# A change to a kernel

A Trainium2 kernel in Tile. Each change is traced through the code before it is run; then its result is given, and at the end why.

## The inputs

From the reference program:

~~~python
D_MODEL = 1024
BATCH = 1
SEQ = 1024
DEPTH = 1
ATT_HEADS = 8
ATT_HEAD_DIM = 64
ATT_WIDTH = ATT_HEADS * ATT_HEAD_DIM
ATT_PATTERNS = ((128, 1), (512, 4), (2048, 16))
ATT_BLOCK = 128
SSD_HEADS = 8
SSD_HEAD_DIM = 64
SSD_WIDTH = SSD_HEADS * SSD_HEAD_DIM
SSD_GROUPS = 2
SSD_STATE = 128
SSD_CHUNK = 128
SSD_CONV_CH = SSD_WIDTH + 2 * SSD_GROUPS * SSD_STATE
DT_MIN = 0.001
DT_MAX = 0.1
LRU_WIDTH = 512
LRU_BLOCKS = 8
LRU_BLOCK_W = LRU_WIDTH // LRU_BLOCKS
LRU_C = 8.0
CONV_WIDTH = 4
D_MIX = ATT_WIDTH + SSD_WIDTH + LRU_WIDTH
IN_COLS = 3 * ATT_WIDTH + SSD_WIDTH + SSD_CONV_CH + SSD_HEADS + 2 * LRU_WIDTH
D_FF = ((8 * D_MODEL + 3 * 256 - 1) // (3 * 256)) * 256
NORM_EPS = 1e-6
SSD_NORM_EPS = 1e-5
kernel_name = 'hybrid_dilated_attn_ssd_rglru_block'
~~~

The reference program's inputs, by name, type and shape:

~~~text
x: float32 [1, 1024, 1024]
norm_mix: float32 [1, 1024]
w_in: float32 [1, 1024, 4104]
ssd_conv_w: float32 [1, 4, 1024]
ssd_conv_b: float32 [1, 1024]
ssd_dt_bias: float32 [1, 8]
ssd_a_log: float32 [1, 8]
ssd_d: float32 [1, 8]
ssd_norm: float32 [1, 512]
lru_conv_w: float32 [1, 4, 512]
lru_conv_b: float32 [1, 512]
lru_wa: float32 [1, 8, 64, 64]
lru_ba: float32 [1, 512]
lru_wx: float32 [1, 8, 64, 64]
lru_bx: float32 [1, 512]
lru_lambda: float32 [1, 512]
w_out: float32 [1, 1536, 1024]
norm_ffn: float32 [1, 1024]
w_gate: float32 [1, 1024, 2816]
w_up: float32 [1, 1024, 2816]
w_down: float32 [1, 2816, 1024]
norm_final: float32 [1024]
~~~

## The kernel

This version passes the check below.

~~~python
from contextlib import ExitStack
import concourse.bass as bass
import concourse.tile as tile
from concourse import mybir
from concourse._compat import with_exitstack
F32 = mybir.dt.float32
F32R = mybir.dt.float32r
AF = mybir.ActivationFunctionType
ALU = mybir.AluOpType
AX = mybir.AxisListType
PSUM = bass.MemoryType.PSUM
DRAM = bass.MemoryType.DRAM
P = 128
S = 1024
H2 = 512
KD = 8
NH = 8
NFF = 22
PC = {}
_o = 0
for _n, _w in (("g_mix", 8), ("g_ffn", 8), ("g_fin", 8), ("scw", 32), ("scb", 8), ("lcw", 16), ("lcb", 4),
               ("lba", 4), ("lbx", 4), ("lam", 4), ("snorm", 4), ("dskip", 4), ("dtb", 8), ("alog", 8)):
    PC[_n] = (_o, _w)
    _o += _w
NPC = _o
@with_exitstack
def tile_hybrid_block(ctx: ExitStack, tc: tile.TileContext, xT, w_in, w_dt, w_out, w_gu, w_dn, lru_g, prm,
                      c_ident, c_tri, c_sel, c_last, c_alibi, outT, probe=None, stop=None):
    nc = tc.nc
    V, A, G, T = nc.vector, nc.scalar, nc.gpsimd, nc.tensor
    dma = nc.sync.dma_start
    const = ctx.enter_context(tc.tile_pool(name="const", bufs=1))
    hp = ctx.enter_context(tc.tile_pool(name="hp", bufs=16))
    ep = ctx.enter_context(tc.tile_pool(name="ep", bufs=4))
    wp = ctx.enter_context(tc.tile_pool(name="wp", bufs=2))
    sm = ctx.enter_context(tc.tile_pool(name="sm", bufs=2))
    dr = ctx.enter_context(tc.tile_pool(name="dr", bufs=1, space=DRAM))
    psm = ctx.enter_context(tc.tile_pool(name="psm", bufs=2, space=PSUM))
    pctx = ExitStack()
    ps2 = pctx.enter_context(tc.tile_pool(name="ps2", bufs=2, space=PSUM))
    ps1 = pctx.enter_context(tc.tile_pool(name="ps1", bufs=2, space=PSUM))
    def slot(pool, tag, dt=F32, bufs=None):
        return pool.tile([P, S], dt, name=tag, tag=tag, bufs=bufs)
    def ev():
        return slot(ep, "e")
    def f(ap):
        return ap.bitcast(F32)
    def sub(eng, out, a, b):
        eng.tensor_tensor(out=out, in0=a, in1=b, op=ALU.subtract)
    def mul(eng, out, a, b):
        eng.tensor_tensor(out=out, in0=a, in1=b, op=ALU.mult)
    def add(eng, out, a, b):
        eng.tensor_tensor(out=out, in0=a, in1=b, op=ALU.add)
    def act(out, in_, func, **kw):
        A.activation(out=out, in_=in_, func=func, **kw)
    def split(src, hi, lo, le=None):
        act(hi, src, AF.Copy)
        sub(le or V, lo, src, f(hi))
    wcount = [0]
    def wload(src, n=S):
        st = wp.tile([P, S], F32, name="wst", tag="wst", bufs=2)
        dma(out=st[:, :n], in_=src)
        hi = wp.tile([P, S], F32R, name="whi", tag="whi")
        lo = wp.tile([P, S], F32R, name="wlo", tag="wlo")
        wcount[0] += 1
        split(st[:, :n], hi[:, :n], lo[:, :n], G if wcount[0] % 3 == 0 else V)
        return hi, lo
    def proj_unit(ps, whi, wlo, ahi, alo, nk, half, first=True, last=True):
        sl = slice(half * H2, half * H2 + H2)
        n, tot = 0, 3 * nk
        for k in range(nk):
            ws = slice(k * P, k * P + P)
            for w, a in ((whi, ahi[k]), (whi, alo[k]), (wlo, ahi[k])):
                T.matmul(ps, lhsT=w[:, ws], rhs=a[:, sl], start=(first and n == 0), stop=(last and n == tot - 1))
                n += 1
    pr = const.tile([P, NPC], F32, name="pr")
    def pc(name, i=0, n=1, rows=slice(0, P)):
        o, w = PC[name]
        return pr[rows, o + i:o + i + n]
    ident = const.tile([P, P], F32, name="ident")
    tri = const.tile([P, P], F32, name="tri")
    elast = const.tile([P, P], F32, name="elast")
    ones = const.tile([P, P], F32, name="ones")
    rB = const.tile([P, S], F32, name="rB", tag="rB")
    V.memset(ones, 1.0)
    def rsqrt_small(out, sums, n, eps):
        w = out.shape[-1]
        v = sm.tile([P, 8], F32, name="rv", tag="rv")[:, :w]
        y = sm.tile([P, 8], F32, name="ry", tag="ry")[:, :w]
        V.tensor_scalar(out=v, in0=sums, scalar1=1.0 / n, scalar2=eps, op0=ALU.mult, op1=ALU.add)
        act(y, v, AF.Sqrt)
        V.reciprocal(out=out, in_=y)
        mul(V, y, out, out)
        mul(V, y, y, v)
        V.tensor_scalar(out=y, in0=y, scalar1=-0.5, scalar2=1.5, op0=ALU.mult, op1=ALU.add)
        mul(V, out, out, y)
    def rnorm(sums, out, n, eps, ps1, ps2):
        pn = ps1.tile([P, 8], F32, name="p1", tag="p1")
        for tb in range(8):
            T.matmul(pn[:, tb:tb + 1], lhsT=sums[:, tb * P:tb * P + P], rhs=ones[:, 0:1], start=True, stop=True)
        rn = sm.tile([P, 8], F32, name="rn", tag="rn")
        rsqrt_small(rn, pn, n, eps)
        pb = ps2.tile([P, S], F32, name="p2", tag="p2")
        for tb in range(8):
            rb = sm.tile([P, P], F32, name="rb", tag="rb")
            V.tensor_scalar(out=rb, in0=ones, scalar1=rn[:, tb:tb + 1], scalar2=None, op0=ALU.mult)
            T.matmul(pb[:, tb * P:tb * P + P], lhsT=rb, rhs=ident, start=True, stop=True)
        V.tensor_copy(out, pb)
    dma(out=pr, in_=prm)
    hhi, hlo = [], []
    with tc.tile_pool(name="np", bufs=2) as npool:
        ssum = [slot(npool, "ssum"), slot(npool, "ssum")]
        for k in range(KD):
            xt = slot(npool, "xt", bufs=4)
            dma(out=xt, in_=xT[k * P:k * P + P, :])
            if k == 0:
                dma(out=ident, in_=c_ident)
            hi, lo = slot(hp, "h", F32R), slot(hp, "h", F32R)
            act(hi, xt, AF.Copy, scale=pc("g_mix", k))
            V.scalar_tensor_tensor(out=lo, in0=xt, scalar=pc("g_mix", k), in1=f(hi), op0=ALU.mult, op1=ALU.subtract)
            hhi.append(hi)
            hlo.append(lo)
            if k < 2:
                act(ssum[k], xt, AF.Square)
            else:
                sq = slot(npool, "sq")
                act(sq, xt, AF.Square)
                add((V, G)[k % 2], ssum[k % 2], ssum[k % 2], sq)
        add(V, ssum[0], ssum[0], ssum[1])
        rnorm(ssum[0], rB, 1024.0, 1e-6, ps1, ps2)
    if probe:
        probe("rB", rB)
    dma(out=tri, in_=c_tri)
    dma(out=elast, in_=c_last)
    def in_proj(chunk, dst):
        whi, wlo = wload(w_in[chunk])
        for hf in range(2):
            ps = psm.tile([P, H2], F32, name="mm", tag="mm")
            proj_unit(ps, whi, wlo, hhi, hlo, KD, hf)
            sl = slice(hf * H2, hf * H2 + H2)
            mul(V, dst[:, sl], ps, rB[:, sl])
    def softplus_small(dst, x, shape, neg=False):
        t = [sm.tile(shape, F32, name=f"sp{i}", tag=f"sp{i}", bufs=1) for i in range(5)]
        y, d, w, w2, q = t
        act(y, x, AF.Abs)
        act(y, y, AF.Exp, scale=-1.0)
        V.tensor_scalar(out=d, in0=y, scalar1=2.0, scalar2=None, op0=ALU.add)
        V.reciprocal(out=d, in_=d)
        mul(V, w, y, d)
        mul(V, w2, w, w)
        V.tensor_scalar(out=q, in0=w2, scalar1=2.0 / 17.0, scalar2=2.0 / 15.0, op0=ALU.mult, op1=ALU.add)
        for c in (13.0, 11.0, 9.0, 7.0, 5.0, 3.0, 1.0):
            mul(V, q, q, w2)
            V.tensor_scalar(out=q, in0=q, scalar1=2.0 / c, scalar2=None, op0=ALU.add)
        mul(V, q, q, w)
        V.tensor_scalar(out=d, in0=x, scalar1=(-1.0 if neg else 1.0), scalar2=0.0, op0=ALU.mult, op1=ALU.max)
        add(V, dst, d, q)
    def conv(y, x, wname, bname, c):
        act(y, x, AF.Identity, scale=pc(wname, 4 * c + 3), bias=pc(bname, c))
        for k in range(3):
            d = 3 - k
            V.scalar_tensor_tensor(out=y[:, d:], in0=x[:, :S - d], scalar=pc(wname, 4 * c + k), in1=y[:, d:],
                                   op0=ALU.mult, op1=ALU.add)
    yspill = dr.tile([4, P, S], F32, name="yspill")
    qkv = dr.tile([12, P, S], F32, name="qkv")
    ssd_ctx = ExitStack()
    sp = ssd_ctx.enter_context(tc.tile_pool(name="sp", bufs=1))
    xs = sp.tile([P, 4, S], F32, name="xs")
    bct = sp.tile([P, 4, S], F32, name="bct")
    sel = sp.tile([40, NH * P], F32R, name="sel")
    acT = sp.tile([40, S], F32R, name="acT")
    selst = ev()
    dma(out=selst[:40, :], in_=c_sel)
    act(sel, selst[:40, :], AF.Copy)
    clam = const.tile([P, 4], F32, name="clam")
    softplus_small(clam, pc("lam", 0, 4), [P, 4], neg=True)
    V.tensor_scalar(out=clam, in0=clam, scalar1=-8.0, scalar2=None, op0=ALU.mult)
    with tc.tile_pool(name="lp", bufs=1) as lp:
        gst = ev()
        V.memset(gst, 0.0)
        gv = gst.rearrange("p (m c x) -> p m c x", m=2, c=4)
        for b in range(2):
            dma(out=gv[64 * b:64 * b + 64, :, :, 64 * b:64 * b + 64],
                in_=lru_g.rearrange("m (c b) k x -> b k m c x", b=2)[b])
        ghi, glo = slot(lp, "ghi", F32R), slot(lp, "glo", F32R)
        split(gst, ghi, glo)
        for c in range(4):
            xp = ev()
            in_proj(28 + c, xp)
            g = slot(lp, "g")
            in_proj(24 + c, g)
            xc = slot(lp, "xc", bufs=2)
            conv(xc, xp, "lcw", "lcb", c)
            xh, xl = slot(lp, "xh", F32R), slot(lp, "xl", F32R)
            split(xc, xh, xl)
            ri = []
            for m, bname in ((0, "lba"), (1, "lbx")):
                t = slot(lp, "ri", bufs=2)
                pg = ps2.tile([P, S], F32, name="p2", tag="p2")
                ws = slice((4 * m + c) * P, (4 * m + c) * P + P)
                for hf in range(2):
                    sl = slice(hf * H2, hf * H2 + H2)
                    for n, (w, a) in enumerate(((ghi, xh), (ghi, xl), (glo, xh))):
                        T.matmul(pg[:, sl], lhsT=w[:, ws], rhs=a[:, sl], start=(n == 0), stop=(n == 2))
                act(t, pg, AF.Sigmoid, bias=pc(bname, c))
                ri.append(t)
            r, i = ri
            a, a2 = slot(lp, "la"), slot(lp, "la2")
            act(a, r, AF.Exp, scale=clam[:, c:c + 1])
            act(r, r, AF.Tanh, scale=clam[:, c:c + 1])
            mul(G, i, i, xc)
            act(a2, a, AF.Square)
            V.scalar_tensor_tensor(out=a2, in0=a2, scalar=1.0, in1=r, op0=ALU.add, op1=ALU.mult)
            act(a2, a2, AF.Sqrt, scale=-1.0)
            mul(V, i, a2, i)
            V.tensor_tensor_scan(out=a2, data0=a, data1=i, initial=0.0, op0=ALU.mult, op1=ALU.add)
            act(g, g, AF.Gelu_apprx_tanh)
            mul(V, g, a2, g)
            dma(out=yspill[c], in_=g)
            if probe:
                probe(f"lru{c}", g)
    wd = ev()
    dma(out=wd[:, :64], in_=w_dt)
    wdt = const.tile([P, KD, 40], F32R, name="wdt")
    V.memset(f(wdt), 0.0)
    wdv = wd[:, :64].rearrange("p (k c) -> p k c", c=8)
    act(wdt[:, :, 0:8], wdv, AF.Copy)
    sub(V, wdt[:, :, 32:40], wdv, f(wdt[:, :, 0:8]))
    dtr = ev()[0:8, :]
    pd = ps2.tile([P, S], F32, name="p2", tag="p2")
    for hf in range(2):
        sl = slice(hf * H2, hf * H2 + H2)
        for k in range(KD):
            T.matmul(pd[0:40, sl], lhsT=wdt[:, k, :], rhs=hhi[k][:, sl], start=(k == 0), stop=(k == KD - 1))
            if k < KD - 1:
                T.matmul(pd[0:8, sl], lhsT=wdt[:, k + 1, 0:8], rhs=hlo[k + 1][:, sl], start=False, stop=False)
            if k == 0:
                T.matmul(pd[0:8, sl], lhsT=wdt[:, 0, 0:8], rhs=hlo[0][:, sl], start=False, stop=False)
    act(dtr, pd[32:40, :], AF.Copy)
    add(V, dtr, pd[0:8, :], dtr)
    mul(V, dtr, dtr, rB[0:8, :])
    pt = ps1.tile([P, 64], F32, name="p1", tag="p1")
    for c in range(8):
        T.transpose(pt[:, 8 * c:8 * c + 8], dtr[:, c * P:c * P + P], ident[0:8, 0:8])
    dt = const.tile([P, 8, NH], F32, name="dt")
    add(V, dt, pt.rearrange("p (c h) -> p c h", h=8), pc("dtb", 0, 8).unsqueeze(1).broadcast_to([P, 8, NH]))
    dtf = dt.rearrange("p c h -> p (c h)")
    softplus_small(dtf, dtf, [P, 64])
    ab = const.tile([P, 8], F32, name="ab")
    act(ab, pc("alog", 0, 8), AF.Exp)
    V.tensor_scalar(out=ab, in0=ab, scalar1=-1.0, scalar2=None, op0=ALU.mult)
    da = const.tile([P, 8, NH], F32, name="da")
    mul(V, da, dt, ab.unsqueeze(1).broadcast_to([P, 8, NH]))
    pa = ps1.tile([P, 64], F32, name="p1", tag="p1")
    T.matmul(pa, lhsT=tri, rhs=da.rearrange("p c h -> p (c h)"), start=True, stop=True)
    acs = const.tile([P, 8, NH], F32, name="acs")
    V.tensor_copy(acs.rearrange("p c h -> p (c h)"), pa)
    pl = ps1.tile([P, 64], F32, name="p1", tag="p1")
    T.matmul(pl, lhsT=elast, rhs=acs.rearrange("p c h -> p (c h)"), start=True, stop=True)
    dec = const.tile([P, 8, NH], F32, name="dec")
    cdec = const.tile([P, 8, NH], F32, name="cdec")
    act(cdec.rearrange("p c h -> p (c h)"), pl, AF.Exp)
    sub(V, dec, pl.rearrange("p (c h) -> p c h", h=8), acs)
    act(dec, dec, AF.Exp)
    pat = ps2.tile([P, S], F32, name="p2", tag="p2")
    for c in range(8):
        T.transpose(pat[0:8, c * P:c * P + P], acs[:, c, :], ident)
    V.memset(f(acT), 0.0)
    act(acT[0:8, :], pat[0:8, :], AF.Copy)
    sub(V, acT[32:40, :], pat[0:8, :], f(acT[0:8, :]))
    if probe:
        probe("dt", dt)
        probe("acs", acs)
    for c in (4, 5, 6, 7, 0, 1, 2, 3):
        xp = ev()
        in_proj(16 + c, xp)
        y = bct[:, c - 4, :] if c >= 4 else xs[:, c, :]
        conv(y, xp, "scw", "scb", c)
        act(y, y, AF.Silu)
    pctx.close()
    dsk = pc("dskip", 0, 4)
    wctx = ExitStack()
    wk = wctx.enter_context(tc.tile_pool(name="wk", bufs=2))
    psw = wctx.enter_context(tc.tile_pool(name="psw", bufs=1, space=PSUM))
    prevf, prevs = [None, None], [None, None]
    def ssd_front(c, g):
        cs = slice(c * P, c * P + P)
        hs = slice(4 * g, 4 * g + 4)
        bc = wk.tile([P, 2, 2, P], F32R, name="bc", tag="bc")
        split(bct[:, g::2, cs], bc[:, 0], bc[:, 1], G)
        pA = psw.tile([P, 512], F32, name="pA", tag="pA", bufs=2)
        for p in range(2):
            T.transpose(pA[:, p * P:p * P + P], xs[:, 2 * g + p, cs], ident)
        T.transpose(pA[:, 256:384], bct[:, g, cs], ident)
        for n, (w, a) in enumerate(((0, 0), (0, 1), (1, 0))):
            T.matmul(pA[:, 384:512], lhsT=bc[:, w, 0, :], rhs=bc[:, a, 1, :], start=(n == 0), stop=(n == 2))
        xd = wk.tile([P, 2, 4, 64], F32, name="xd", tag="xd")
        mul(V, xd[:, 0], pA[:, 0:256].rearrange("p (h d) -> p h d", h=4),
            dt[:, c, hs].unsqueeze(2).broadcast_to([P, 4, 64]))
        xds = wk.tile([P, 2, 4, 64], F32R, name="xds", tag="xds")
        split(xd[:, 0], xds[:, 0], xds[:, 1])
        gm = wk.tile([P, P], F32, name="gm", tag="gm")
        mul(V, gm, pA[:, 384:512], tri)
        xg = xs[:, 2 * g:2 * g + 2, cs]
        mul(G, xg, xg, dsk[:, 2 * g:2 * g + 2].unsqueeze(2).broadcast_to([P, 2, P]))
        prev = prevs[g]
        if c < 7:
            bt = wk.tile([P, 2, P], F32R, name="bt", tag="bt")
            split(pA[:, 256:384], bt[:, 0], bt[:, 1])
            mul(G, xd[:, 1], xd[:, 0], dec[:, c, hs].unsqueeze(2).broadcast_to([P, 4, 64]))
            xws = wk.tile([P, 2, 256], F32R, name="xws", tag="xws")
            split(xd[:, 1].rearrange("p h d -> p (h d)"), xws[:, 0], xws[:, 1], G)
            pS = psw.tile([P, 256], F32, name="pS", tag="pS")
            for n, (w, a) in enumerate(((0, 0), (0, 1), (1, 0))):
                T.matmul(pS, lhsT=bt[:, w], rhs=xws[:, a], start=(n == 0), stop=(n == 2))
            nf = wk.tile([P, 4, 64], F32, name="nf", tag="nf", bufs=4)
            psv = pS.rearrange("p (h d) -> p h d", h=4)
            if c > 0:
                mul(G, nf, prevf[g], cdec[:, c, hs].unsqueeze(2).broadcast_to([P, 4, 64]))
                add(V, nf, psv, nf)
            else:
                V.tensor_copy(nf, psv)
            prevf[g] = nf
            prevs[g] = wk.tile([P, 2, 256], F32R, name="prevs", tag="prevs", bufs=4)
            split(nf.rearrange("p h d -> p (h d)"), prevs[g][:, 0], prevs[g][:, 1], G)
        return bc, xds, gm, prev
    def ssd_back(c, g, bc, xds, gm, prev):
        cs = slice(c * P, c * P + P)
        pB = psw.tile([P, 4, P], F32, name="pB", tag="pB")
        for e in range(4):
            h = 4 * g + e
            T.matmul(pB[:, e, :], lhsT=sel[:, h * P:h * P + P], rhs=acT[:, cs], start=True, stop=True)
        mt = wk.tile([P, 4, P], F32, name="mt", tag="mt")
        for e in range(4):
            V.tensor_scalar(out=mt[:, e, :], in0=pB[:, e, :], scalar1=acs[:, c, 4 * g + e:4 * g + e + 1],
                            scalar2=0.0, op0=ALU.subtract, op1=ALU.min)
        xg = xs[:, 2 * g:2 * g + 2, cs]
        if c > 0:
            yx = wk.tile([P, 2, 2, P], F32, name="yx", tag="yx")
            for e in range(2):
                es = slice(64 * e, 64 * e + 64)
                act(yx[es, 1], pB[es].rearrange("p (a e) i -> p a e i", e=2)[:, :, e, :], AF.Exp)
            pO = psw.tile([P, 2, P], F32, name="pO", tag="pO")
            for p in range(2):
                ws = slice(p * P, p * P + P)
                for n, (w, a) in enumerate(((0, 0), (0, 1), (1, 0))):
                    T.matmul(pO[:, p, :], lhsT=prev[:, w, ws], rhs=bc[:, a, 1, :], start=(n == 0), stop=(n == 2))
            mul(V, yx[:, 0], pO, yx[:, 1])
            add(G, xg, xg, yx[:, 0])
        act(mt, mt, AF.Exp)
        mul(V, mt, mt, gm.unsqueeze(1).broadcast_to([P, 4, P]))
        mh = wk.tile([P, 4, P], F32R, name="mh", tag="mh")
        ml = wk.tile([P, 4, P], F32R, name="ml", tag="ml")
        split(mt, mh, ml)
        pY = psw.tile([64, 4, P], F32, name="pY", tag="pY")
        for e in range(4):
            for n, (w, a) in enumerate(((0, mh), (0, ml), (1, mh))):
                T.matmul(pY[:, e, :], lhsT=xds[:, w, e, :], rhs=a[:, e, :], start=(n == 0), stop=(n == 2))
        for e in range(2):
            es = slice(64 * e, 64 * e + 64)
            add(V, xg[es], pY.rearrange("p (a e) i -> p a e i", e=2)[:, :, e, :], xg[es])
    units = [(c, g) for c in range(8) for g in range(2)]
    fr = ssd_front(*units[0])
    for u, (c, g) in enumerate(units):
        nx = ssd_front(*units[u + 1]) if u + 1 < len(units) else None
        ssd_back(c, g, *fr)
        fr = nx
    wctx.close()
    if probe:
        for p in range(4):
            probe(f"ssdy{p}", xs[:, p, :])
    pctx = ExitStack()
    ps2 = pctx.enter_context(tc.tile_pool(name="ps2b", bufs=2, space=PSUM))
    ps1 = pctx.enter_context(tc.tile_pool(name="ps1b", bufs=2, space=PSUM))
    def qkv_chunk(j):
        t = ev()
        in_proj(j, t)
        if j < 8:
            dma(out=qkv[j], in_=t)
            return
        vt = ev()
        for hf in range(2):
            pv = ps1.tile([P, H2], F32, name="p1", tag="p1")
            for tb in range(4):
                o = (4 * hf + tb) * P
                T.transpose(pv[:, tb * P:tb * P + P], t[:, o:o + P], ident)
            act(vt[:, hf * H2:hf * H2 + H2], pv, AF.Copy)
        dma(out=qkv[j], in_=vt)
    for p in range(4):
        for j in (p, 4 + p, 8 + p):
            qkv_chunk(j)
    for g in range(2):
        ssq = []
        for p in (2 * g, 2 * g + 1):
            z = ev()
            in_proj(12 + p, z)
            act(z, z, AF.Silu)
            mul(G, xs[:, p, :], xs[:, p, :], z)
            act(z, xs[:, p, :], AF.Square)
            ssq.append(z)
        add(G, ssq[0], ssq[0], ssq[1])
        rg = ev()
        rnorm(ssq[0], rg, 256.0, 1e-5, ps1, ps2)
        for p in (2 * g, 2 * g + 1):
            V.scalar_tensor_tensor(out=xs[:, p, :], in0=xs[:, p, :], scalar=pc("snorm", p), in1=rg,
                                   op0=ALU.mult, op1=ALU.mult)
            if probe:
                probe(f"ssd{p}", xs[:, p, :])
    def to_y(src):
        hi, lo = slot(hp, "h", F32R), slot(hp, "h", F32R)
        split(src, hi, lo)
        return hi, lo
    yssd = [to_y(xs[:, p, :]) for p in range(4)]
    ssd_ctx.close()
    pctx.close()
    x1 = []
    for n in range(8):
        t = slot(hp, "h")
        dma(out=t, in_=xT[n * P:n * P + P, :])
        x1.append(t)
    def out_proj(m, ys, done=None):
        for nn in range(4):
            whi, wlo = wload(w_out[m, nn])
            for n in (2 * nn, 2 * nn + 1):
                o = (n % 2) * H2
                for hf in range(2):
                    ps = psm.tile([P, H2], F32, name="mm", tag="mm")
                    proj_unit(ps, whi[:, o:o + H2], wlo[:, o:o + H2], [y[0] for y in ys], [y[1] for y in ys], 4, hf)
                    sl = slice(hf * H2, hf * H2 + H2)
                    add(V, x1[n][:, sl], ps, x1[n][:, sl])
                if done:
                    done(n)
    at_ctx = ExitStack()
    ap_ = at_ctx.enter_context(tc.tile_pool(name="ap", bufs=1))
    psa = at_ctx.enter_context(tc.tile_pool(name="psa", bufs=1, space=PSUM))
    att = ap_.tile([P, 4, S], F32, name="att")
    yatt = []
    vs = [None] * 4
    def load_v(p):
        vst = slot(ap_, "ld", bufs=4)
        dma(out=vst, in_=qkv[8 + p])
        vs[p] = []
        for j in range(4):
            t = ap_.tile([P, 2, 2, P], F32R, name="vs", tag="vs", bufs=6)
            vv = vst[:, j * 256:j * 256 + 256].rearrange("p (t h d) -> p t h d", t=2, h=2)
            act(t[:, :, :, 0:64], vv, AF.Copy)
            sub(G, t[:, :, :, 64:128], vv, f(t[:, :, :, 0:64]))
            vs[p].append(t)
    def load_qk(h):
        p, es = h // 2, slice(64 * (h % 2), 64 * (h % 2) + 64)
        q, k = slot(ap_, "ld", bufs=4), slot(ap_, "ld", bufs=4)
        for t, j in ((q, p), (k, 4 + p)):
            dma(out=t[0:64, :], in_=qkv[j, es, :])
            dma(out=t[64:128, :], in_=qkv[j, es, :])
        qs, ks, kl = (slot(ap_, "qkl", F32R, bufs=4) for _ in range(3))
        act(qs, q, AF.Copy, scale=0.125)
        act(ks, k, AF.Copy)
        V.scalar_tensor_tensor(out=qs[64:128, :], in0=q[64:128, :], scalar=0.125, in1=f(qs[64:128, :]),
                               op0=ALU.mult, op1=ALU.subtract)
        sub(V, kl[0:64, :], k[0:64, :], f(ks[0:64, :]))
        tab = slot(ap_, "ld", bufs=4)
        dma(out=tab, in_=c_alibi[h])
        return qs, ks, kl, tab
    def att_scores(h, qq, qs, ks, kl, tab):
        pes = []
        for qi in range(2):
            qb = 2 * qq + qi
            nk = (qb + 1) * P
            qc = slice(qb * P, qb * P + P)
            pe = slot(ap_, "pe", bufs=4)
            mx = sm.tile([P, 5], F32, name="mx", tag="mx", bufs=6)
            last = None
            for k0 in range(0, nk, H2):
                kc = slice(k0, min(nk, k0 + H2))
                w = kc.stop - k0
                sc = psa.tile([P, H2], F32, name="sc", tag="sc", bufs=3)
                T.matmul(sc[:, :w], lhsT=qs[:, qc], rhs=ks[:, kc], start=True, stop=False)
                T.matmul(sc[:, :w], lhsT=qs[0:64, qc], rhs=kl[0:64, kc], start=False, stop=True)
                o = S - nk
                m = mx[:, 0:1] if k0 == 0 else mx[:, 4:5]
                V.tensor_tensor_reduce(out=pe[:, kc], in0=sc[:, :w], in1=tab[:, o + k0:o + kc.stop], scale=1.0,
                                       scalar=(-3.0e38 if k0 == 0 else last), op0=ALU.add, op1=ALU.max, accum_out=m)
                last = m
            V.tensor_scalar(out=mx[:, 1:2], in0=last, scalar1=-1.0, scalar2=None, op0=ALU.mult)
            act(pe[:, :nk], pe[:, :nk], AF.Exp, bias=mx[:, 1:2], accum_out=mx[:, 2:3])
            V.reciprocal(out=mx[:, 3:4], in_=mx[:, 2:3])
            mul(G, pe[:, :nk], pe[:, :nk], mx[:, 3:4].broadcast_to([P, nk]))
            pes.append(pe)
        return pes
    def att_values(h, qq, pes):
        p, hh = h // 2, h % 2
        es = slice(64 * hh, 64 * hh + 64)
        po = psa.tile([P, 256], F32, name="po", tag="po")
        nkb = 2 * qq + 2
        for k2 in range(qq + 1):
            pt = psa.tile([P, 2, 256], F32, name="pt", tag="pt", bufs=2)
            for j in range(2):
                kb = 2 * k2 + j
                for qi in range(2):
                    if kb <= 2 * qq + qi:
                        T.transpose(pt[:, j, qi * P:qi * P + P], pes[qi][:, kb * P:kb * P + P], ident)
            pth = ap_.tile([P, 2, 256], F32R, name="pth", tag="pth", bufs=4)
            ptl = ap_.tile([P, 2, 256], F32R, name="ptl", tag="ptl", bufs=4)
            if k2 < qq:
                split(pt, pth, ptl)
            else:
                split(pt[:, 0, :], pth[:, 0, :], ptl[:, 0, :])
                split(pt[:, 1, P:], pth[:, 1, P:], ptl[:, 1, P:])
            for j in range(2):
                kb = 2 * k2 + j
                q0 = P if kb == nkb - 1 else 0
                va, ph, plo = vs[p][k2][:, j, hh, :], pth[:, j, q0:], ptl[:, j, q0:]
                if kb == 0:
                    T.matmul(po, lhsT=va, rhs=ph, start=True, stop=False)
                T.matmul(po[0:64, q0:], lhsT=va[:, 0:64], rhs=plo, start=False, stop=False)
                if kb > 0:
                    T.matmul(po[:, q0:], lhsT=va, rhs=ph, start=False, stop=(kb == nkb - 1))
        ac = att[es, p, qq * 256:qq * 256 + 256]
        act(ac, po[64:128, :], AF.Copy)
        add(V, ac, po[0:64, :], ac)
    def load_lru():
        ys = []
        for c in range(4):
            t = ev()
            dma(out=t, in_=yspill[c])
            ys.append(to_y(t))
        return ys
    pend = None
    for h in range(NH):
        if h % 2 == 0:
            load_v(h // 2)
        qk = load_qk(h)
        for qq in range(4):
            pes = att_scores(h, qq, *qk)
            if pend:
                att_values(*pend)
            pend = (h, qq, pes)
        if h == 3:
            out_proj(1, yssd)
        if h == 6:
            out_proj(2, load_lru())
    att_values(*pend)
    if probe:
        for p in range(4):
            probe(f"att{p}", att[:, p, :])
    yatt = [to_y(att[:, p, :]) for p in range(4)]
    at_ctx.close()
    ps2 = ctx.enter_context(tc.tile_pool(name="ps2c", bufs=1, space=PSUM))
    ps1 = ctx.enter_context(tc.tile_pool(name="ps1c", bufs=2, space=PSUM))
    fp = ctx.enter_context(tc.tile_pool(name="fp", bufs=1))
    h2h, h2l = [None] * 8, [None] * 8
    ssum2 = slot(fp, "ssum2")
    def norm2(n):
        hi, lo = slot(fp, "h2", F32R, bufs=16), slot(fp, "h2", F32R, bufs=16)
        act(hi, x1[n], AF.Copy, scale=pc("g_ffn", n))
        V.scalar_tensor_tensor(out=lo, in0=x1[n], scalar=pc("g_ffn", n), in1=f(hi), op0=ALU.mult, op1=ALU.subtract)
        h2h[n], h2l[n] = hi, lo
        if n == 0:
            act(ssum2, x1[n], AF.Square)
        else:
            sq = ev()
            act(sq, x1[n], AF.Square)
            add(G, ssum2, ssum2, sq)
    out_proj(0, yatt, norm2)
    if probe:
        for n in range(8):
            probe(f"x1_{n}", x1[n])
    r2 = const.tile([P, S], F32, name="r2", tag="rB")
    rnorm(ssum2, r2, 1024.0, 1e-6, ps1, ps2)
    GS = 2
    for g in range(NFF // GS):
        sh, sl_ = [], []
        for j in range(GS):
            ff = g * GS + j
            ghi_, glo_ = wload(w_gu[0, ff])
            sg = ev()
            for hf in range(2):
                ps = psm.tile([P, H2], F32, name="mm", tag="mm")
                proj_unit(ps, ghi_, glo_, h2h, h2l, KD, hf)
                hs = slice(hf * H2, hf * H2 + H2)
                mul(V, sg[:, hs], ps, r2[:, hs])
            act(sg, sg, AF.Silu)
            mul(G, sg, sg, r2)
            uhi, ulo = wload(w_gu[1, ff])
            hi, lo = slot(hp, "h", F32R), slot(hp, "h", F32R)
            for hf in range(2):
                ps = psm.tile([P, H2], F32, name="mm", tag="mm")
                proj_unit(ps, uhi, ulo, h2h, h2l, KD, hf)
                hs = slice(hf * H2, hf * H2 + H2)
                mul(V, sg[:, hs], ps, sg[:, hs])
                split(sg[:, hs], hi[:, hs], lo[:, hs])
            sh.append(hi)
            sl_.append(lo)
        wds = [wload(w_dn[g * GS + j]) for j in range(GS)]
        for hf in range(2):
            hs = slice(hf * H2, hf * H2 + H2)
            for n in range(8):
                ps = psm.tile([P, H2], F32, name="mm", tag="mm")
                for j in range(GS):
                    ws = slice(n * P, n * P + P)
                    for m, (w, a) in enumerate(((wds[j][0], sh[j]), (wds[j][0], sl_[j]), (wds[j][1], sh[j]))):
                        T.matmul(ps, lhsT=w[:, ws], rhs=a[:, hs], start=(j == 0 and m == 0),
                                 stop=(j == GS - 1 and m == 2))
                add(V, x1[n][:, hs], ps, x1[n][:, hs])
    if probe:
        for n in range(8):
            probe(f"x2_{n}", x1[n])
    for hf in range(2):
        hs = slice(hf * H2, hf * H2 + H2)
        sq0 = ssum2[:, hs]
        act(sq0, x1[0][:, hs], AF.Square)
        for n in range(1, 8):
            sq = ev()[:, :H2]
            act(sq, x1[n][:, hs], AF.Square)
            add(V, sq0, sq0, sq)
        pn = ps1.tile([P, 4], F32, name="p1", tag="p1")
        for tb in range(4):
            T.matmul(pn[:, tb:tb + 1], lhsT=sq0[:, tb * P:tb * P + P], rhs=ones[:, 0:1], start=True, stop=True)
        rn = sm.tile([P, 8], F32, name="rn", tag="rn")
        rsqrt_small(rn[:, :4], pn, 1024.0, 1e-6)
        pb = ps1.tile([P, H2], F32, name="p1", tag="p1")
        for tb in range(4):
            rb = sm.tile([P, P], F32, name="rb", tag="rb")
            V.tensor_scalar(out=rb, in0=ones, scalar1=rn[:, tb:tb + 1], scalar2=None, op0=ALU.mult)
            T.matmul(pb[:, tb * P:tb * P + P], lhsT=rb, rhs=ident, start=True, stop=True)
        for n in range(8):
            V.scalar_tensor_tensor(out=x1[n][:, hs], in0=x1[n][:, hs], scalar=pc("g_fin", n), in1=pb,
                                   op0=ALU.mult, op1=ALU.mult)
            dma(out=outT[n * P:n * P + P, hs], in_=x1[n][:, hs])
def _constants():
    import numpy as np
    ident = np.eye(P, dtype=np.float32)
    tri = np.triu(np.ones((P, P), np.float32))
    last = np.zeros((P, P), np.float32)
    last[P - 1, :] = 1.0
    sel = np.zeros((40, NH, P), np.float32)
    for h in range(NH):
        sel[h, h, :] = 1.0
        sel[32 + h, h, :] = 1.0
    d = np.arange(P)[:, None] + 7 * P - np.arange(S)[None, :]
    mult = ((d >= 0) & (d <= 128)).astype(np.int64) + ((d >= 0) & (d % 4 == 0) & (d <= 512)) \
        + ((d >= 0) & (d % 16 == 0) & (d <= 2048))
    ln = np.log(np.maximum(mult, 1).astype(np.float64))
    slopes = 2.0 ** (-8.0 * np.arange(1, NH + 1) / NH)
    alibi = np.where(mult[None] > 0, -slopes[:, None, None] * d[None] + ln[None], -1.0e30).astype(np.float32)
    return {"c_ident": ident, "c_tri": tri, "c_sel": sel.reshape(40, NH * P), "c_last": last, "c_alibi": alibi}
def _lay_out(i):
    import numpy as np
    a = {k: np.asarray(v) for k, v in i.items()}
    w_in = a["w_in"][0]
    cols = np.concatenate([np.arange(0, 3072), np.arange(3080, 4104)])
    w_main = w_in[:, cols].reshape(KD, P, 32, P).transpose(2, 1, 0, 3).reshape(32, P, S)
    w_dt = w_in[:, 3072:3080].reshape(KD, P, 8).transpose(1, 0, 2).reshape(P, 64)
    w_out = a["w_out"][0].reshape(3, 4, P, 4, 2, P).transpose(0, 3, 2, 4, 1, 5).reshape(3, 4, P, S)
    w_gu = np.stack([a[n][0].reshape(KD, P, NFF, P).transpose(2, 1, 0, 3).reshape(NFF, P, S)
                     for n in ("w_gate", "w_up")])
    w_dn = a["w_down"][0].reshape(NFF, P, S)
    lru_g = np.stack([a["lru_wa"][0], a["lru_wx"][0]])
    prm = np.zeros((P, NPC), np.float32)
    def put(name, v):
        o, w = PC[name]
        prm[:, o:o + w] = v
    def chan(v):
        return v.reshape(-1, P).T
    put("g_mix", chan(a["norm_mix"][0]))
    put("g_ffn", chan(a["norm_ffn"][0]))
    put("g_fin", chan(a["norm_final"]))
    put("scw", a["ssd_conv_w"][0].reshape(4, 8, P).transpose(2, 1, 0).reshape(P, 32))
    put("scb", chan(a["ssd_conv_b"][0]))
    put("lcw", a["lru_conv_w"][0].reshape(4, 4, P).transpose(2, 1, 0).reshape(P, 16))
    put("lcb", chan(a["lru_conv_b"][0]))
    put("lba", chan(a["lru_ba"][0]))
    put("lbx", chan(a["lru_bx"][0]))
    put("lam", chan(a["lru_lambda"][0]))
    put("snorm", chan(a["ssd_norm"][0]))
    put("dskip", chan(np.repeat(a["ssd_d"][0], 64)))
    put("dtb", np.broadcast_to(a["ssd_dt_bias"][0], (P, 8)))
    put("alog", np.broadcast_to(a["ssd_a_log"][0], (P, 8)))
    arrays = {"xT": a["x"][0].T, "w_in": w_main, "w_dt": w_dt, "w_out": w_out, "w_gu": w_gu, "w_dn": w_dn,
              "lru_g": lru_g, "prm": prm}
    arrays.update(_constants())
    return {k: np.ascontiguousarray(v) for k, v in arrays.items()}
def kernel(**inputs):
    import numpy as np
    import concourse.bacc as bacc
    from concourse.bass_utils import run_bass_kernel_spmd
    arrays = _lay_out(inputs)
    nc = bacc.Bacc("TRN2", target_bir_lowering=False, num_devices=1)
    args = [nc.dram_tensor(k, v.shape, mybir.dt.from_np(v.dtype), kind="ExternalInput").ap()
            for k, v in arrays.items()]
    args.append(nc.dram_tensor("outT", (S, S), F32, kind="ExternalOutput").ap())
    with tile.TileContext(nc) as tc:
        tile_hybrid_block(tc, *args)
    r = run_bass_kernel_spmd(nc, [arrays], core_ids=[0])
    return np.ascontiguousarray(r.results[0]["outT"].T)[None]
~~~

## The check

Each version is built for the chip and then run in the instruction-level simulator with its race detector on. The run must end, and the outputs must be finite and agree with the reference within bounds. A version can fail by a data race, a semaphore race, a deadlock, NaN or inf, wrong values, a read of memory that it has not written, or a refusal by the build. The simulator fills memory that was never written with NaN and refuses most reads of bytes that still belong to an earlier tile. Tile gives a tile its slot at its first write; tiles of one tag take their slots in the order in which the code first writes them, while other ready work may be reordered; a deadlock over slots is found when the kernel is built.

## Change 1, to the kernel above

~~~diff
--- before.py
+++ after.py
@@ -56,14 +56,12 @@
     def split(src, hi, lo, le=None):
         act(hi, src, AF.Copy)
         sub(le or V, lo, src, f(hi))
-    wcount = [0]
-    def wload(src, n=S):
+    def wload(src, pool=None, le=None):
         st = wp.tile([P, S], F32, name="wst", tag="wst", bufs=2)
-        dma(out=st[:, :n], in_=src)
-        hi = wp.tile([P, S], F32R, name="whi", tag="whi")
-        lo = wp.tile([P, S], F32R, name="wlo", tag="wlo")
-        wcount[0] += 1
-        split(st[:, :n], hi[:, :n], lo[:, :n], G if wcount[0] % 3 == 0 else V)
+        dma(out=st, in_=src)
+        hi = (pool or wp).tile([P, S], F32R, name="whi", tag="whi")
+        lo = (pool or wp).tile([P, S], F32R, name="wlo", tag="wlo")
+        split(st, hi, lo, le or V)
         return hi, lo
     def proj_unit(ps, whi, wlo, ahi, alo, nk, half, first=True, last=True):
         sl = slice(half * H2, half * H2 + H2)
@@ -83,6 +81,7 @@
     ones = const.tile([P, P], F32, name="ones")
     rB = const.tile([P, S], F32, name="rB", tag="rB")
     V.memset(ones, 1.0)
+    eps = const.tile([P, 1], F32, name="eps")
     def rsqrt_small(out, sums, n, eps):
         w = out.shape[-1]
         v = sm.tile([P, 8], F32, name="rv", tag="rv")[:, :w]
@@ -107,6 +106,7 @@
             T.matmul(pb[:, tb * P:tb * P + P], lhsT=rb, rhs=ident, start=True, stop=True)
         V.tensor_copy(out, pb)
     dma(out=pr, in_=prm)
+    act(eps, ones[:, 0:1], AF.Sqrt)
     hhi, hlo = [], []
     with tc.tile_pool(name="np", bufs=2) as npool:
         ssum = [slot(npool, "ssum"), slot(npool, "ssum")]
@@ -114,9 +114,10 @@
             xt = slot(npool, "xt", bufs=4)
             dma(out=xt, in_=xT[k * P:k * P + P, :])
             if k == 0:
+                w0 = wload(w_in[28])
                 dma(out=ident, in_=c_ident)
             hi, lo = slot(hp, "h", F32R), slot(hp, "h", F32R)
-            act(hi, xt, AF.Copy, scale=pc("g_mix", k))
+            V.tensor_scalar(out=hi, in0=xt, scalar1=pc("g_mix", k), scalar2=None, op0=ALU.mult)
             V.scalar_tensor_tensor(out=lo, in0=xt, scalar=pc("g_mix", k), in1=f(hi), op0=ALU.mult, op1=ALU.subtract)
             hhi.append(hi)
             hlo.append(lo)
@@ -130,10 +131,13 @@
         rnorm(ssum[0], rB, 1024.0, 1e-6, ps1, ps2)
     if probe:
         probe("rB", rB)
-    dma(out=tri, in_=c_tri)
-    dma(out=elast, in_=c_last)
-    def in_proj(chunk, dst):
-        whi, wlo = wload(w_in[chunk])
+    def in_proj(chunk, dst, w=None, ps=None, le=None):
+        whi, wlo = w or wload(w_in[chunk], le=le)
+        if ps is not None:
+            for hf in range(2):
+                proj_unit(ps[:, hf * H2:hf * H2 + H2], whi, wlo, hhi, hlo, KD, hf)
+            mul(V, dst, ps, rB)
+            return
         for hf in range(2):
             ps = psm.tile([P, H2], F32, name="mm", tag="mm")
             proj_unit(ps, whi, wlo, hhi, hlo, KD, hf)
@@ -169,15 +173,15 @@
     bct = sp.tile([P, 4, S], F32, name="bct")
     sel = sp.tile([40, NH * P], F32R, name="sel")
     acT = sp.tile([40, S], F32R, name="acT")
-    selst = ev()
-    dma(out=selst[:40, :], in_=c_sel)
-    act(sel, selst[:40, :], AF.Copy)
     clam = const.tile([P, 4], F32, name="clam")
     softplus_small(clam, pc("lam", 0, 4), [P, 4], neg=True)
     V.tensor_scalar(out=clam, in0=clam, scalar1=-8.0, scalar2=None, op0=ALU.mult)
     with tc.tile_pool(name="lp", bufs=1) as lp:
+        xp0, g0 = ev(), slot(lp, "g", bufs=2)
+        in_proj(28, xp0, w=w0, ps=ps2.tile([P, S], F32, name="p2", tag="p2"))
+        in_proj(24, g0, ps=ps2.tile([P, S], F32, name="p2", tag="p2"))
         gst = ev()
-        V.memset(gst, 0.0)
+        G.memset(gst, 0.0)
         gv = gst.rearrange("p (m c x) -> p m c x", m=2, c=4)
         for b in range(2):
             dma(out=gv[64 * b:64 * b + 64, :, :, 64 * b:64 * b + 64],
@@ -185,10 +189,12 @@
         ghi, glo = slot(lp, "ghi", F32R), slot(lp, "glo", F32R)
         split(gst, ghi, glo)
         for c in range(4):
-            xp = ev()
-            in_proj(28 + c, xp)
-            g = slot(lp, "g")
-            in_proj(24 + c, g)
+            if c == 0:
+                xp, g = xp0, g0
+            else:
+                xp, g = ev(), slot(lp, "g", bufs=2)
+                in_proj(28 + c, xp)
+                in_proj(24 + c, g)
             xc = slot(lp, "xc", bufs=2)
             conv(xc, xp, "lcw", "lcb", c)
             xh, xl = slot(lp, "xh", F32R), slot(lp, "xl", F32R)
@@ -219,6 +225,11 @@
             dma(out=yspill[c], in_=g)
             if probe:
                 probe(f"lru{c}", g)
+    dma(out=tri, in_=c_tri)
+    dma(out=elast, in_=c_last)
+    selst = ev()
+    dma(out=selst[:40, :], in_=c_sel)
+    act(sel, selst[:40, :], AF.Copy)
     wd = ev()
     dma(out=wd[:, :64], in_=w_dt)
     wdt = const.tile([P, KD, 40], F32R, name="wdt")
@@ -386,9 +397,11 @@
                 T.transpose(pv[:, tb * P:tb * P + P], t[:, o:o + P], ident)
             act(vt[:, hf * H2:hf * H2 + H2], pv, AF.Copy)
         dma(out=qkv[j], in_=vt)
-    for p in range(4):
+    def qkv_pair(p):
         for j in (p, 4 + p, 8 + p):
             qkv_chunk(j)
+    qkv_pair(0)
+    qkv_pair(1)
     for g in range(2):
         ssq = []
         for p in (2 * g, 2 * g + 1):
@@ -411,6 +424,8 @@
         split(src, hi, lo)
         return hi, lo
     yssd = [to_y(xs[:, p, :]) for p in range(4)]
+    qkv_pair(2)
+    qkv_pair(3)
     ssd_ctx.close()
     pctx.close()
     x1 = []
@@ -420,7 +435,7 @@
         x1.append(t)
     def out_proj(m, ys, done=None):
         for nn in range(4):
-            whi, wlo = wload(w_out[m, nn])
+            whi, wlo = wload(w_out[m, nn], le=G)
             for n in (2 * nn, 2 * nn + 1):
                 o = (n % 2) * H2
                 for hf in range(2):
@@ -453,11 +468,10 @@
             dma(out=t[0:64, :], in_=qkv[j, es, :])
             dma(out=t[64:128, :], in_=qkv[j, es, :])
         qs, ks, kl = (slot(ap_, "qkl", F32R, bufs=4) for _ in range(3))
-        act(qs, q, AF.Copy, scale=0.125)
+        act(qs, q, AF.Copy)
         act(ks, k, AF.Copy)
-        V.scalar_tensor_tensor(out=qs[64:128, :], in0=q[64:128, :], scalar=0.125, in1=f(qs[64:128, :]),
-                               op0=ALU.mult, op1=ALU.subtract)
-        sub(V, kl[0:64, :], k[0:64, :], f(ks[0:64, :]))
+        sub(G, qs[64:128, :], q[64:128, :], f(qs[64:128, :]))
+        sub(G, kl[0:64, :], k[0:64, :], f(ks[0:64, :]))
         tab = slot(ap_, "ld", bufs=4)
         dma(out=tab, in_=c_alibi[h])
         return qs, ks, kl, tab
@@ -478,7 +492,7 @@
                 T.matmul(sc[:, :w], lhsT=qs[0:64, qc], rhs=kl[0:64, kc], start=False, stop=True)
                 o = S - nk
                 m = mx[:, 0:1] if k0 == 0 else mx[:, 4:5]
-                V.tensor_tensor_reduce(out=pe[:, kc], in0=sc[:, :w], in1=tab[:, o + k0:o + kc.stop], scale=1.0,
+                V.tensor_tensor_reduce(out=pe[:, kc], in0=sc[:, :w], in1=tab[:, o + k0:o + kc.stop], scale=0.125,
                                        scalar=(-3.0e38 if k0 == 0 else last), op0=ALU.add, op1=ALU.max, accum_out=m)
                 last = m
             V.tensor_scalar(out=mx[:, 1:2], in0=last, scalar1=-1.0, scalar2=None, op0=ALU.mult)
@@ -567,66 +581,73 @@
             probe(f"x1_{n}", x1[n])
     r2 = const.tile([P, S], F32, name="r2", tag="rB")
     rnorm(ssum2, r2, 1024.0, 1e-6, ps1, ps2)
-    GS = 2
-    for g in range(NFF // GS):
-        sh, sl_ = [], []
-        for j in range(GS):
-            ff = g * GS + j
-            ghi_, glo_ = wload(w_gu[0, ff])
-            sg = ev()
-            for hf in range(2):
-                ps = psm.tile([P, H2], F32, name="mm", tag="mm")
-                proj_unit(ps, ghi_, glo_, h2h, h2l, KD, hf)
-                hs = slice(hf * H2, hf * H2 + H2)
-                mul(V, sg[:, hs], ps, r2[:, hs])
-            act(sg, sg, AF.Silu)
-            mul(G, sg, sg, r2)
-            uhi, ulo = wload(w_gu[1, ff])
-            hi, lo = slot(hp, "h", F32R), slot(hp, "h", F32R)
-            for hf in range(2):
-                ps = psm.tile([P, H2], F32, name="mm", tag="mm")
-                proj_unit(ps, uhi, ulo, h2h, h2l, KD, hf)
-                hs = slice(hf * H2, hf * H2 + H2)
-                mul(V, sg[:, hs], ps, sg[:, hs])
-                split(sg[:, hs], hi[:, hs], lo[:, hs])
-            sh.append(hi)
-            sl_.append(lo)
-        wds = [wload(w_dn[g * GS + j]) for j in range(GS)]
+    psd = ctx.enter_context(tc.tile_pool(name="psd", bufs=2, space=PSUM))
+    def gate_up(ff):
+        ghi_, glo_ = wload(w_gu[0, ff])
+        sg = ev()
         for hf in range(2):
+            ps = psm.tile([P, H2], F32, name="mm", tag="mm")
+            proj_unit(ps, ghi_, glo_, h2h, h2l, KD, hf)
             hs = slice(hf * H2, hf * H2 + H2)
+            mul(V, sg[:, hs], ps, r2[:, hs])
+        act(sg, sg, AF.Silu)
+        mul(G, sg, sg, r2)
+        uhi, ulo = wload(w_gu[1, ff])
+        hi, lo = slot(hp, "h", F32R), slot(hp, "h", F32R)
+        for hf in range(2):
+            ps = psm.tile([P, H2], F32, name="mm", tag="mm")
+            proj_unit(ps, uhi, ulo, h2h, h2l, KD, hf)
+            hs = slice(hf * H2, hf * H2 + H2)
+            mul(V, sg[:, hs], ps, sg[:, hs])
+            split(sg[:, hs], hi[:, hs], lo[:, hs])
+        return hi, lo
+    def down(ffs, ss, halves=((0, H2), (H2, H2))):
+        wds = [wload(w_dn[ff], pool=fp, le=G) for ff in ffs]
+        for o, w in halves:
+            hs = slice(o, o + w)
             for n in range(8):
-                ps = psm.tile([P, H2], F32, name="mm", tag="mm")
-                for j in range(GS):
-                    ws = slice(n * P, n * P + P)
-                    for m, (w, a) in enumerate(((wds[j][0], sh[j]), (wds[j][0], sl_[j]), (wds[j][1], sh[j]))):
-                        T.matmul(ps, lhsT=w[:, ws], rhs=a[:, hs], start=(j == 0 and m == 0),
-                                 stop=(j == GS - 1 and m == 2))
+                ws = slice(n * P, n * P + P)
+                ps = psd.tile([P, H2], F32, name="dn", tag="dn")[:, :w]
+                for j in range(len(ffs)):
+                    for m, (wt, a) in enumerate(((wds[j][0], ss[j][0]), (wds[j][0], ss[j][1]), (wds[j][1], ss[j][0]))):
+                        T.matmul(ps, lhsT=wt[:, ws], rhs=a[:, hs], start=(j == 0 and m == 0),
+                                 stop=(j == len(ffs) - 1 and m == 2))
                 add(V, x1[n][:, hs], ps, x1[n][:, hs])
-    if probe:
-        for n in range(8):
-            probe(f"x2_{n}", x1[n])
-    for hf in range(2):
-        hs = slice(hf * H2, hf * H2 + H2)
+            if len(halves) > 2:
+                final(o, w)
+    def final(o, w):
+        hs = slice(o, o + w)
         sq0 = ssum2[:, hs]
         act(sq0, x1[0][:, hs], AF.Square)
         for n in range(1, 8):
-            sq = ev()[:, :H2]
+            sq = ev()[:, :w]
             act(sq, x1[n][:, hs], AF.Square)
             add(V, sq0, sq0, sq)
+        nb = w // P
         pn = ps1.tile([P, 4], F32, name="p1", tag="p1")
-        for tb in range(4):
+        for tb in range(nb):
             T.matmul(pn[:, tb:tb + 1], lhsT=sq0[:, tb * P:tb * P + P], rhs=ones[:, 0:1], start=True, stop=True)
         rn = sm.tile([P, 8], F32, name="rn", tag="rn")
-        rsqrt_small(rn[:, :4], pn, 1024.0, 1e-6)
+        rsqrt_small(rn[:, :nb], pn[:, :nb], 1024.0, 1e-6)
         pb = ps1.tile([P, H2], F32, name="p1", tag="p1")
-        for tb in range(4):
+        for tb in range(nb):
             rb = sm.tile([P, P], F32, name="rb", tag="rb")
             V.tensor_scalar(out=rb, in0=ones, scalar1=rn[:, tb:tb + 1], scalar2=None, op0=ALU.mult)
             T.matmul(pb[:, tb * P:tb * P + P], lhsT=rb, rhs=ident, start=True, stop=True)
         for n in range(8):
-            V.scalar_tensor_tensor(out=x1[n][:, hs], in0=x1[n][:, hs], scalar=pc("g_fin", n), in1=pb,
+            V.scalar_tensor_tensor(out=x1[n][:, hs], in0=x1[n][:, hs], scalar=pc("g_fin", n), in1=pb[:, :w],
                                    op0=ALU.mult, op1=ALU.mult)
             dma(out=outT[n * P:n * P + P, hs], in_=x1[n][:, hs])
+    GS = 2
+    pend = None
+    for g in range(NFF // GS):
+        ss = []
+        for j in range(GS):
+            ss.append(gate_up(g * GS + j))
+            if j == 0 and pend:
+                down(*pend)
+        pend = (range(g * GS, g * GS + GS), ss)
+    down(*pend, halves=((0, H2), (H2, 256), (H2 + 256, 256)))
 def _constants():
     import numpy as np
     ident = np.eye(P, dtype=np.float32)
@@ -642,7 +663,7 @@
         + ((d >= 0) & (d % 16 == 0) & (d <= 2048))
     ln = np.log(np.maximum(mult, 1).astype(np.float64))
     slopes = 2.0 ** (-8.0 * np.arange(1, NH + 1) / NH)
-    alibi = np.where(mult[None] > 0, -slopes[:, None, None] * d[None] + ln[None], -1.0e30).astype(np.float32)
+    alibi = np.where(mult[None] > 0, 8.0 * (-slopes[:, None, None] * d[None] + ln[None]), -1.0e30).astype(np.float32)
     return {"c_ident": ident, "c_tri": tri, "c_sel": sel.reshape(40, NH * P), "c_last": last, "c_alibi": alibi}
 def _lay_out(i):
     import numpy as np
~~~

### Trace

1. The hunks in order.
- `wload`: `n` and `wcount` go; `pool` and `le` arrive. Tags `wst`, `whi`, `wlo`; the latter two may now live in another pool.
- `eps` is a new const tile, written by `act(eps, ones[:, 0:1], AF.Sqrt)`.
- `w0 = wload(w_in[28])` is hoisted; `hi` moves to Vector `tensor_scalar`.
- `in_proj` gains `w`, `ps`, `le`; the `ps` branch uses a two-bank `p2` tile.
- `sel`, `tri` and `elast` loads move after the LRU loop; `xp0`, `g0` are made first; tag `g` gets 2 bufs; `gst` is zeroed on GpSimd.
- `qkv_pair(2)` and `(3)` move behind `yssd`, tags `e`, `mm`, `whi`, `h`.
- `out_proj` splits on GpSimd; the 0.125 moves from `qs` into the reduce scale, with `c_alibi` times 8.
- The feed-forward becomes `gate_up`, `down`, `final`, with new PSUM pool `psd` and `wload(..., pool=fp, le=G)`.

2. Front operands. `eps` reads `ones` after `V.memset(ones, 1.0)`. The parameter `eps` of `rsqrt_small` shadows the tile, so 1e-6 still reaches it. `hi` from `tensor_scalar` is xt times g_mix, all in SBUF, and `lo` subtracts that stored value, so the pair stays consistent. Closed.

3. `w0` takes one of two `whi` slots; `in_proj(24, g0, ...)` takes the other. Is `w0` freed? Its only readers are the matmuls of `in_proj(28, xp0, w=w0, ...)`, which need only `hhi`, `hlo` and a `p2` slot. The last `p2` user was `rnorm`, emptied by `V.tensor_copy(out, pb)`. Each half of the new p2 tile is one 2 KiB bank with its own start. The Vector multiply has one PSUM input. Closed.

4. Moved constants. `tri` is first read in `T.matmul(pa, lhsT=tri, ...)`, `elast` in `pl`, `sel` in `ssd_back`; all lie after the moved loads. `ident` is still loaded at k == 0, before `rnorm`. `gst` is zeroed by GpSimd and then overwritten by the DMA into `gv`, a dependency on a tile that Tile tracks. Closed by those lines.

5. SBUF space is tight in the attention phase, so it is added up. Pool `ap`: att 16, ld 16, vs 6×2 = 12, qkl 16, pe 16, pth 8, ptl 8 = 92 KiB. hp 64, ep 16, wp 24. Sum 196 KiB = 200704 bytes. const: pr 480, four squares 2048, rB 4096, wdt 1280, five [P, 64] tiles 1280, clam 32, ab 32, eps 32 = 9280. sm: rv, ry, rn 192, rb 1024, sp0 to sp4 1280, mx 6×32 = 192, giving 2688. Total 212672. The Trainium skill's SBUF page gives about 208 KiB usable. It fits with about 160 bytes left. LRU phase: hp, ep, wp 104, sp 40, lp 48 KiB plus 11968 bytes is 208576. Feed-forward: fp is 4 + 64 + 4 + 4 = 76 KiB, with 104 and 11968 bytes, about 192 KiB. All fit. That last sum already counts one `whi` and one `wlo` slot in `fp`.

6. PSUM in the last phase: `psm` 2 banks, `ps2c` one two-bank tile, `ps1c` 2, `psd` 2 = 8 banks. The PSUM page of the Trainium skill gives eight per partition. Fits.

7. `qkv_pair(2)` behind `yssd`. hp has 16 slots, all held by `hhi` and `hlo`. `to_y` first writes an `h` tile, which must wait until one of these is released; their last readers are now in `qkv_pair(3)`. Is that a cycle? The chunks of pairs 2 and 3 need `wp`, `ep`, `psm`, `ps1` slots, `rB` and `hhi`/`hlo`. The `e` tiles `z` and `rg` are released by the `scalar_tensor_tensor` on `xs`, not by `to_y`. `to_y` holds no `e`, `mm` or `whi` slot. So those chunks are ready work and can go ahead, after which `to_y` gets its slots. The `h` order stays yssd, then x1. No cycle in the data; it rests on ready work being allowed past a blocked write, which the stated scheduler rule permits.

8. Attention scale. Scores now give (q·k + 8·bias) × 0.125 = 0.125 q·k + bias, with the stored maximum after scaling. The mask becomes -1.25e29, still far above the seed -3.0e38, and its exponential is 0. `qs` low part is `q - f(qs)` on partitions 64 to 127 for all operands. Consistent. Closed.

9. Feed-forward slots. The pool is `fp = ctx.enter_context(tc.tile_pool(name="fp", bufs=1))`, untouched. `wload` calls `(pool or wp).tile([P, S], F32R, name="whi", tag="whi")` with no `bufs`, so in `fp` the tag `whi` has one slot, and `wlo` one slot. The first `down` comes at g = 1, j = 0 with ffs = range(0, 2). `wds = [wload(w_dn[ff], pool=fp, le=G) for ff in ffs]` makes two pairs, hi0/lo0 and hi1/lo1. Can both be live in one slot?
- hi0 is written by `act(hi, src, AF.Copy)` and takes the slot.
- hi1's first write waits for the release of hi0, which depends on every reader of hi0.
- The readers are the j = 0 matmuls for n = 0..7 in both halves: 2×8×2 = 32 reads of `wds[0][0]`, the last at half 1, n = 7.

10. Could matmuls be reordered so that all j = 0 reads finish first? The `ps` tile of n = 0 is closed only by the j = 1, m = 2 matmul (`stop=(j == len(ffs) - 1 and m == 2)`), which reads `wds[1][1]`/`wds[1][0]`, and is then drained by `add(V, x1[n][:, hs], ps, x1[n][:, hs])`. Tag `dn` has two slots, so n = 0 and n = 1 may start on j = 0. The n = 2 tile needs the slot of n = 0 or n = 1, so it needs one of their adds, which needs that tile's j = 1 matmul, hence hi1. hi1 needs hi0 released, hence the n = 2..7 reads. The cycle closes: hi1 write → hi0 release → n = 2, j = 0 matmul → `dn` slot → n = 0 or n = 1 add → that tile's j = 1 matmul → hi1 write. `lo` has the same cycle. No order breaks it, since two `dn` slots cannot hold 16 open groups.

11. Remaining places. `gate_up(1)` inserted around `down` uses `wp` slots, separate from `fp`. Its `h` tiles: 8 for x1 plus up to 6 live pairs' tiles stay within 16. `final` is called for widths 512, 256, 256; `nb` is 4, 2, 2 and `pn[:, :nb]` matches `rn[:, :nb]`. `h2h` stays read by each `gate_up`. These show nothing further.

12. Weighing. The riskier-looking move of `qkv_pair` behind `yssd` closes only through reordering. The single-slot `whi`/`wlo` of `fp`, with two tiles needed together, is certain on every schedule. Slot deadlocks are found at build, before any simulated value. Space and operand checks gave no refusal ahead of it. The forecast is a deadlock over slots in the first `down`.

Verdict before the run: it deadlocks (chance of passing: 3 in 100).

### Result

The version deadlocked.

~~~text
DeadlockException: Deadlock detected!
Tile whi_7278 (needed by I-7280, InstActivation from kernel.py::55) is waiting for a slot of tag 'whi' (without tag= or offset=, a tile's tag is its name) of pool 'fp' (bufs=1); all of that tag's slots are held by whi_7272.
Tile dn_7298 (needed by I-7299, InstMatmult from kernel.py::613) is waiting for a slot of tag 'dn' (without tag= or offset=, a tile's tag is its name) of pool 'psd' (bufs=2); all of that tag's slots are held by dn_7282, dn_7290.
Tile wst_7666 (needed by I-7667, InstDMACopy from kernel.py::61) is waiting for a slot of tag 'wst' (without tag= or offset=, a tile's tag is its name) of pool 'wp' (bufs=2); all of that tag's slots are held by wst_7276, wst_7660.
Tile h_7602 (needed by I-7630, InstActivation from kernel.py::55) is waiting for a slot of tag 'h' (without tag= or offset=, a tile's tag is its name) of pool 'hp' (bufs=16); all of that tag's slots are held by h_3861, h_3863, h_3865, h_3867, h_3869, h_3871, h_3873, h_3875, h_6962, h_6963, h_7087, h_7088, h_7212, h_7213, h_7477, h_7478.
If the tiles on a line above must be live at the same time, raise bufs= for their tag or give some of them another tag.
  line 713, in kernel: with tile.TileContext(nc) as tc:
~~~

## Trying a fix

Steps 9 and 10 found this fault: whi_7278 waits on whi_7272 in the one slot of `fp`, while dn_7298 waits on dn_7282 and dn_7290 in `psd`. One cure is to let both weight pairs of `wds` live together, with two slots each for `whi` and `wlo`.

~~~diff
--- before.py
+++ after.py
@@ -60,6 +60,6 @@
         st = wp.tile([P, S], F32, name="wst", tag="wst", bufs=2)
         dma(out=st, in_=src)
-        hi = (pool or wp).tile([P, S], F32R, name="whi", tag="whi")
-        lo = (pool or wp).tile([P, S], F32R, name="wlo", tag="wlo")
+        hi = (pool or wp).tile([P, S], F32R, name="whi", tag="whi", bufs=2)
+        lo = (pool or wp).tile([P, S], F32R, name="wlo", tag="wlo", bufs=2)
         split(st, hi, lo, le or V)
         return hi, lo
~~~

Both pairs of a `down` can now be written before its first sum closes, so the `dn` slots drain. The next `down` waits only for the previous one, which needs nothing later. `fp` grows by 8 KiB to 84 KiB; with 104 KiB and 11968 bytes the sum is 204480, below about 208 KiB. `wp` keeps its two slots. The residual risk is a value or race fault that the build error hid. Chance of passing: 88 in 100.

The patched version passed the check.

The run confirms that two slots each for `whi` and `wlo` close the slot wait, and the hidden value or race fault did not appear; the patched version was not run on a chip. The patch cures the fault for the check, adds no order and keeps the change whole, at 8 KiB of `fp`. "waits only for the previous one" is false: a `down` also needs its own `gate_up` tiles and `wst` staging.

## Why change 1 failed

The deciding rule comes from the message and the code: all tiles of a tag share its slots in a pool, and a slot returns only after its tile's last access, read or write. The `wst` and `h` lines are backlog.

Before the change the same two weight pairs used `wp`, whose `bufs=2` held both. `pool=fp` moved them to a pool opened with `bufs=1`, and the tile calls gave no count of their own.

On a chip. The build stops while the instructions are being ordered, so no program exists and nothing reaches a chip.

The trace in hindsight. Steps 9 and 10 decided it.

Step 7 is false in "The `e` tiles `z` and `rg` are released by the `scalar_tensor_tensor`": that line frees only `rg`; `ssq[1]` is freed by `add(G, ...)`, `ssq[0]` by the matmuls of `rnorm`.
Step 10 is false in "which reads `wds[1][1]`/`wds[1][0]`": of the weight tiles, the m = 2 matmul reads only `wds[1][1]`.
Step 11 is false in "`gate_up(1)` inserted around `down`": the first `down` lies between `gate_up(2)` and `gate_up(3)`. Its "up to 6" is also wrong: 8 besides `x1`, and the message lists 16 held.

Steps 3 and 9 are false where they give the matmuls as the only readers of the hi tile of `w0` and of hi0: `sub(le or V, lo, src, f(hi))` in `split` reads it too. The cycle does not change.

The pass of the patched version bears out the attention scale of step 8. Step 7's conclusion on `h` rested on reordering; the build got past that point.

To carry over. When a tile allocation is redirected to another pool, check that pool's `bufs` for the tag against how many such tiles one loop needs live together, and whether a small PSUM tag prevents the first tile's readers from all running before the second tile exists.
